# A change to a kernel

A Trainium2 kernel in raw Bass. Each change is traced through the code before it is run; then its result is given, and at the end why.

## The inputs

From the reference program:

~~~python
D_MODEL = 1024
BATCH = 1
SEQ = 1024
DEPTH = 2
DEC_BATCH = 1
DEC_SEQ = 256
PAST_LEN = 128
N_EVEN = (DEPTH + 1) // 2
N_ODD = DEPTH // 2
D_FF = 4 * D_MODEL
EPS = 1e-6
GDN_HEADS = 4
GDN_DK = 128
GDN_DV = 128
GDN_CONV = 5
GDN_CHUNK = 64
GDN_W = GDN_HEADS * GDN_DV
GDN_COLS = 4 * GDN_W + 4 * GDN_HEADS
RWKV_HEADS = 8
RWKV_N = 64
RWKV_W = RWKV_HEADS * RWKV_N
RWKV_DECAY_LORA = 64
RWKV_AAA_LORA = 64
RWKV_GATE_LORA = 128
RWKV_LN_EPS = 64e-5
RWKV_COLS = 3 * RWKV_W + 2 * RWKV_DECAY_LORA + 2 * RWKV_AAA_LORA + RWKV_GATE_LORA
P_EVEN = GDN_COLS + RWKV_COLS
MLA_HEADS = 8
MLA_Q_LORA = 256
MLA_KV_LORA = 128
MLA_NOPE = 128
MLA_ROPE = 64
MLA_V = 128
ROPE_BASE = 10000.0
Q_BLOCK = 128
P_ODD = MLA_Q_LORA + MLA_KV_LORA + MLA_ROPE
kernel_name = 'hybrid_gdn_rwkv7_mla_encoder'
~~~

The reference program's inputs, by name, type and shape:

~~~text
x_prompt: float32 [1, 1024, 1024]
x_sample: float32 [1, 256, 1024]
norm_mix_pre: float32 [2, 1024]
norm_mix_post: float32 [2, 1024]
norm_ffn_pre: float32 [2, 1024]
norm_ffn_post: float32 [2, 1024]
w_ff1: float32 [2, 1024, 4096]
w_ff2: float32 [2, 4096, 1024]
w_in_even: float32 [1, 1024, 3984]
w_out_even: float32 [1, 1024, 1024]
gdn_conv: float32 [1, 5, 1536]
gdn_A_log: float32 [1, 2, 4]
gdn_dt_bias: float32 [1, 2, 4]
gdn_o_norm: float32 [1, 128]
rwkv_mu: float32 [1, 2, 1920]
rwkv_w0: float32 [1, 2, 512]
rwkv_w2: float32 [1, 2, 64, 512]
rwkv_a0: float32 [1, 2, 512]
rwkv_a2: float32 [1, 2, 64, 512]
rwkv_g2: float32 [1, 128, 512]
rwkv_k_k: float32 [1, 512]
rwkv_k_a: float32 [1, 512]
rwkv_r_k: float32 [1, 8, 64]
rwkv_ln_g: float32 [1, 512]
rwkv_ln_b: float32 [1, 512]
w_in_odd: float32 [1, 1024, 448]
mla_q_norm: float32 [1, 256]
mla_w_q_b: float32 [1, 256, 1536]
mla_kv_norm: float32 [1, 128]
mla_w_kv_b: float32 [1, 128, 2048]
w_out_odd: float32 [1, 1024, 1024]
~~~

## The kernel

This version passes the check below. Parts that the changes do not touch are left out, as marked.

~~~python
import math
from contextlib import ExitStack
import numpy as np
import concourse.bass as bass
from concourse import mybir
F32 = mybir.dt.float32
F32R = mybir.dt.float32r
I32 = mybir.dt.int32
ACT = mybir.ActivationFunctionType
ALU = mybir.AluOpType
AX = mybir.AxisListType
P = 128
# ... lines 13 to 35 left out
LEVELS = 7
# ... lines 37 to 45 left out
        self.eng, self.sem, self.i, self.per, self.before, self.n = eng, sem, i, per, before, 0
# ... lines 47 to 73 left out
def residual_norm(nc, E, x_src, x_dst, hT, ident, gain_rows, X, g_post, g_pre, up=None, columns=None, rows_stored=None):
# ... lines 75 to 86 left out
    ps = [E.stack.enter_context(nc.psum_tensor(f"{E.tag}_ps{j}", [P, KB, P], F32)) for j in range(2)]
# ... lines 88 to 104 left out
    with nc.Block() as block:
# ... lines 106 to 176 left out
        def _(pool):
            if mixed:
                for t in range(TILES):
                    pool.wait_ge(loaded[t % AHEAD], 16 * (t // AHEAD) + 16)
                    pool.wait_ge(mix_scaled, t + 1)
                    pool.tensor_tensor(x_new(t), X[:, t, :], x_old[t % AHEAD][:, :], ALU.add).then_inc(x_updated, 1)
# ... lines 183 to 279 left out
def in_projections(nc, E, hT, columns, gates, conv_w, mu, o_norm_w, conv_dst, shift_dst, z_dst, ins, after):
    CONV, SHIFT = CONV_BLOCKS // 3, RWKV_BLOCKS // 3
    TURNS = CONV + SHIFT
    LAST = TURNS - 1
# ... lines 284 to 297 left out
    bank = E.banks(8)
# ... lines 299 to 304 left out
    z_loaded, o_norm_loaded, z_w_high, z_w_low, z_product, z_silu, z_done, ab_done = (
        E.sem(n) for n in ("z_loaded", "o_norm_loaded", "z_w_high", "z_w_low", "z_product", "z_silu", "z_done", "ab_done"))
    CREDIT = 3
    with nc.Block() as block:
# ... lines 309 to 381 left out
        def _(pe):
# ... lines 383 to 392 left out
            for t in range(TILES):
                if t == 0:
                    pe.wait_ge(copied, 9 * LAST + 2 + CREDIT)
# ... lines 396 to 400 left out
                for half in range(2):
# ... lines 402 to 405 left out
                    last.then_inc(z_product, 1)
# ... lines 407 to 421 left out
        def _(act):
# ... lines 423 to 450 left out
            turn(LAST, False, False)
            for t in range(TILES):
                act.wait_ge(z_product, 2 * t + 1)
# ... lines 454 to 456 left out
                act.wait_ge(z_product, 2 * t + 2)
                act.activation(z[t % 2][:, H:GW], bank[2 * (t % 4) + 1][:, 0:REST], ACT.Silu).then_inc(z_silu, 1)
        @block.vector
        def _(dve):
# ... lines 461 to 467 left out
            link(dve.tensor_tensor(shift_tap[:, :, 1], raw_tap[:, :, 0], raw_tap[:, :, 1], ALU.add))
            link(dve.tensor_scalar(shift_tap[:, :, 1], shift_tap[:, :, 1], -1.0, 1.0, ALU.mult, ALU.add))
            link(dve.tensor_copy(shift_tap[:, :, 0], raw_tap[:, :, 0]))
            link(dve.tensor_copy(shift_tap[:, :, 2], raw_tap[:, :, 1]))
            def mix(i, turn, tap, n_taps, link):
                reach = n_taps // 2
                for j in range(3):
# ... lines 475 to 478 left out
                    for u in range(n_taps):
# ... lines 480 to 483 left out
                        elif u < n_taps - 1:
                            link(dve.scalar_tensor_tensor(out, src, c, out, ALU.mult, ALU.add))
                        else:
                            dve.scalar_tensor_tensor(out, src, c, out, ALU.mult, ALU.add).then_inc(taps_done, 1)
# ... lines 488 to 508 left out
def feed_forward(nc, E, rows, ident, hT, acc, up, gain_rows, g_post, x_src, x_dst, stored_later=None):
    GB = 2
    GROUPS = D_FF // (GB * P)
    NQ = len(PIECES)
# ... lines 513 to 521 left out
    bank = [ups[j // 2][:, j % 2, :] for j in range(4)]
# ... lines 523 to 536 left out
    LAST = GROUPS - 1
    UP = GB * NQ
    DOWN = TILES * 2
    UNITS = [(q, b) for q in range(NQ) for b in range(GB)]
    BEFORE_FIRST = 4
    TURNS = ((4, 5), (6, 7), (8, 9))
# ... lines 543 to 552 left out
    with nc.Block() as block:
# ... lines 554 to 576 left out
        def _(pe):
# ... lines 578 to 590 left out
            def group(i, first, last_group=False):
                pe.wait_ge(w1_low, i + 1)
                for u, (q, b) in enumerate(UNITS):
# ... lines 594 to 623 left out
            group(LAST, False, True)
        @block.scalar
        def _(act):
# ... lines 627 to 629 left out
            def group(i, first, more):
                def high(u):
                    q, b = UNITS[u]
# ... lines 633 to 638 left out
                for u, (q, b) in enumerate(UNITS):
# ... lines 640 to 662 left out
            group(LAST, False, False)
            act.wait_ge(eps_set, 1)
            for t in range(TILES):
                act.wait_ge(added, DOWN * LAST + (2 * t + 2 + 4))
# ... lines 667 to 670 left out
        def _(pool):
# ... lines 672 to 680 left out
            for t in range(TILES):
                pool.wait_ge(x_loaded[t % RING], 16 * (t // RING) + 16)
                pool.wait_ge(mix_scaled, t + 1)
                pool.tensor_tensor(acc[:, t, :], acc[:, t, :], x_old[t % RING], ALU.add).then_inc(x_updated, 1)
        @block.vector
        def _(dve):
# ... lines 687 to 698 left out
            def group(i, first, last_group=False):
                def low(u):
                    q, b = UNITS[u]
# ... lines 702 to 705 left out
                for u, (q, b) in enumerate(UNITS):
# ... lines 707 to 717 left out
                for u in range(DOWN):
# ... lines 719 to 722 left out
                    else:
                        dve.tensor_tensor(a, a, out_of(u), ALU.add).then_inc(added, 1)
# ... lines 725 to 734 left out
            group(LAST, False, True)
            scale(TILES - 1)
            dve.wait_ge(mix_scaled, TILES)
def prepare_tokens(nc, E, ins, ident, eps, gates, rates, conv_fm, shift_fm, fm_both, fm_dir, tm_both, tm_dir, first):
# ... lines 739 to 758 left out
    bank = E.banks(8)
# ... lines 760 to 781 left out
    with nc.Block() as block:
# ... lines 783 to 989 left out
        def _(pool):
# ... lines 991 to 1003 left out
            for n in range(TILES):
# ... lines 1005 to 1017 left out
                link(pool.tensor_tensor(tb[j][:, 4, :], tb[j][:, 4, :], ln_b, ALU.add))
# ... lines 1019 to 1021 left out
        def _(dve):
            dve.memset(eps[:, :], EPS).then_inc(s["setup"], 1)
            dve.wait_ge(s["params"], PARAMS)
            dve.tensor_scalar(one_ka[:, :], k_a[:, :], -1.0, 1.0, ALU.mult, ALU.add).then_inc(s["setup"], 1)
            dve.wait_ge(s["rate_params"], 16 * 6)
            link = Chain(dve, s["rate_chain"])
            link(dve.tensor_tensor(rc[:, :, :], gates[:, :, 0:2 * GH], bcm(dt[:, :], TILES), ALU.add))
# ... lines 1029 to 1032 left out
            link(dve.tensor_tensor(ra[:, :, :], ra[:, :, :], rb[:, :, :], ALU.add))
# ... lines 1034 to 1042 left out
            for n in range(TILES):
# ... lines 1044 to 1049 left out
                for d in range(2):
# ... lines 1051 to 1053 left out
                    dve.tensor_tensor(k_dir, k_dir, k_rest[j][:, :, :], ALU.add).then_inc(s["k_dir"], 1)
                if n >= 2:
                    dve.wait_ge(td_stored[j], 32 * (n // 2))
                for d in range(2):
                    dve.wait_ge(s["w_product"], 2 * n + d + 1)
                    dve.tensor_tensor(td[d][j][:, :], bank[W_BANK[d]][:, :], w0[:, d * RW:(d + 1) * RW], ALU.add).then_inc(s["w_in"], 1)
# ... lines 1060 to 1062 left out
                link(dve.tensor_tensor(rksum[j][:, :, :], fd[0][j][:, 1, :, :], fd[1][j][:, 1, :, :], ALU.add))
# ... lines 1064 to 1084 left out
            link(dve.tensor_tensor(tb[j][:, 4, :], tb[j][:, 4, :], ln_b, ALU.add))
# ... lines 1086 to 1102 left out
def recurrences(nc, E, ins, ident, rates, shift_fm, fm_both, fm_dir, tm_both, tm_dir, out):
    G, GR = 6, 4
# ... lines 1105 to 1110 left out
    LAST = LEVELS - 1
# ... lines 1112 to 1118 left out
    Y = [E.sb(f"Y{j}", [P, GR, P]) for j in range(2)]
# ... lines 1120 to 1125 left out
    fd = [E.sb(f"fd{d}", [P, 2, RB, P]) for d in range(2)]
    tb = [E.sb(f"tb{d}", [P, 3, GW]) for d in range(2)]
    td = [E.sb(f"td{d}", [P, RW]) for d in range(2)]
    AR = [E.sb(f"AR{d}", [P, RB, 2, P]) for d in range(2)]
    BK = [E.sb(f"BK{d}", [P, 2, RW]) for d in range(2)]
    S_g = [E.sb(f"S_g{d}", [P, GH, P]) for d in range(2)]
    S_r = [E.sb(f"S_r{d}", [P, RB, 2, RN]) for d in range(2)]
    rest = [E.sb(f"rest{d}", [P, RB, 2]) for d in range(2)]
    head_cols = E.sb("head_cols", [P, 2])
    e_pos = [E.sb(f"e_pos{d}", [P, RB, EDGES]) for d in range(2)]
    e_neg = [E.sb(f"e_neg{d}", [P, RB, EDGES]) for d in range(2)]
    KD = [E.sb(f"KD{d}", [P, GH, P]) for d in range(2)]
    grow, decay = E.sb("grow", [P, GH, P]), [E.sb(f"decay{d}", [P, GH, P]) for d in range(2)]
    B = [e[:, :, :].rearrange("p h n -> p (h n)")[:, 0:GR * P].rearrange("p (h n) -> p h n", n=P) for e in e_pos]
    BT, KT = [f[:, 0, :, :] for f in fd], [f[:, 1, :, :] for f in fd]
    R = [gNM[:, :, :], gY[:, :, :]] + [NM[g // 2 - 1][:, :, (g % 2) * RN:(g % 2 + 1) * RN] for g in range(2, G)]
    U = [X[g][:, :, 0:width[g]] for g in range(G)]
    first_inverse = [gB[:, :, :], B[0], B[1]]
    inc_cols = [slice(1, EDGES), slice(0, P)]
    exc_cols = [slice(0, P), slice(1, EDGES)]
    start_col, end_col = [0, P], [P, 0]
    both_levels = E.sb("both_levels", [P, LEVELS, P])
    first_level = E.sb("first_level", [P, P])
    incl = [E.sb(f"incl{d}", [P, P]) for d in range(2)]
    excl = [E.sb(f"excl{d}", [P, P]) for d in range(2)]
    outside = [E.sb(f"outside{d}", [P, P]) for d in range(2)]
    sums = [E.sb(f"sums{d}", [P, EDGES]) for d in range(2)]
    keep = [E.sb(f"keep{d}", [P, TILES]) for d in range(2)]
    ones = E.sb("ones", [P, P])
    ps = E.stack.enter_context(nc.psum_tensor(f"{E.tag}_ps", [P, 8, 512], F32))
    RQ = Q - 1
    UNITS = LAST * RQ
    X_UNITS = UNITS - RQ
    SUM_CONSTS, SHIFT_CONSTS, CONSTS, CLEARED = 16 * 3, 16 * 4, 16 * 6, 12
    DVE_TILES = 7
    PER_DVE, DVE_BEFORE = 33, 11
    names = ("sum_consts", "shift_consts", "consts", "cleared", "g_rows", "g_sums", "g_shift", "g_decay", "gram", "gram_used", "w_sums", "w_exp",
# ... lines 1163 to 1169 stand in the diff
    s = {n: E.sem(n) for n in names}
    ar_in = [E.sem(f"ar_in{d}") for d in range(2)]
    dir_in = [E.sem(f"dir_in{d}") for d in range(2)]
    gdn_in = [E.sem(f"gdn_in{d}") for d in range(2)]
    v_in = [E.sem(f"v_in{d}") for d in range(2)]
    def nth(per, i, o, k):
        return per * i + (per * o + k)
    def head_of(half, slot):
        return 4 * half + 2 * (slot % 2) + slot // 2
    def tile(d, i, o=0):
        return i + o if d == 0 else i * -1 + (TILES - 1 - o)
    def heads(ap, n=P):
        return ap.rearrange("p (h n) -> p h n", n=n)
    def pairs_view(b):
        return ps[:, b:b + 2, :].rearrange("p b (h a n) -> p (b h) a n", h=2, a=2)
    def edges_view(b):
        return ps[:, b:b + 2, 0:2 * EDGES].rearrange("p b (h n) -> p b h n", n=EDGES)
    def by_bank(e):
        return e[:, :, :].rearrange("p (b h) n -> p b h n", h=2)
    def pair_slots(b, pair):
        return ps[:, b, 0:4 * RN].rearrange("p (a b n) -> p b a n", a=2, n=RN)[:, pair, :, :]
    def rate(name, d, t):
        return bc(rates[name][d][:, bass.ds(t, 1), :].rearrange("p o h -> p (o h)"), P)
    def unit(u):
        m, q = divmod(u, RQ)
        return m + 1, q + 1
    def in_halves(ap, m):
        return ap.rearrange("p h (a b n) -> p (h a) b n", b=2, n=1 << m)
    def mixed_halves(pair, m, first, h=None):
        n, rows = 1 << m, pair[:, :, :, :]
        at, blocks = (0, GR * P // (2 * n)) if h is None else (h * P, P // (2 * n))
        step = GR * P if first == 0 else -GR * P
        return bass.AP(rows.tensor, rows.offset + first * GR * P + at, [rows.ap[0], [2 * n, blocks], [step + n, 2], [1, n]])
    def x_halves(q, m, h=None):
        return mixed_halves(Xp[q], m, 1, h)
    def xt_halves(q, m):
        return mixed_halves(XTp[q], m, 0)
# ... lines 1207 to 1215 left out
    with nc.Block() as block:
# ... lines 1217 to 1271 left out
        def _(pe):
# ... lines 1273 to 1295 left out
            def gy(i, o, v):
                m = v + 1
                pe.wait_ge(s["g_masked"], nth(LAST, i, o, m))
# ... lines 1299 to 1301 left out
                else:
                    pe.wait_ge(s["gx_joined"], nth(LAST - 1, i, o, v))
                for h in range(GR):
                    last = pe.matmul(ps[:, 1, h * P:(h + 1) * P], gNM[:, h, :], x_halves(0, m, h), start=True, stop=True)
                last.then_inc(s["gy_product"], 1)
            def gz(i, o, v):
                m = v + 1
                pe.wait_ge(s["g_inner_out"], nth(LAST, i, o, m))
                pe.wait_ge(s["gy_out"], nth(LAST, i, o, m))
                if m < LAST:
# ... lines 1312 to 1316 left out
                last.then_inc(s["gzt_product"], 1)
            def turn(i, n, d, src):
                if n > 0:
                    pe.wait_ge(s["turned_out"], 4 * i + n)
                for k in range(RB):
                    last = pe.transpose(ps[:, 0, k * P:(k + 1) * P], src[d][:, k, :], ident[:, :])
                last.then_inc(s["turned"], 1)
            def pairs(b, src, made, d, half):
                for h in range(GR):
                    head = head_of(half, h)
                    base = RN * (head % 2)
                    last = pe.matmul(ps[:, b + h // 2, (h % 2) * 256:(h % 2) * 256 + 256],
                                     src[d][base:base + RN, head // 2, :], AR[d][base:base + RN, head // 2, :, :],
                                     start=True, stop=True)
                last.then_inc(s[made], 1)
            def b_pairs(i, n):
                d, half = B_ORDER[n]
                if n < 2:
                    pe.wait_ge(s["ar_ready"], 2 * i + n + 1)
                else:
                    pe.wait_ge(s["b_masked"], 4 * i + n - 1)
                    pe.wait_ge(s["b_pairs_used"], 4 * i + n - 1)
                pairs(4 + 2 * (n % 2), BT, "b_pairs", d, half)
            def first(i, q):
                pe.wait_ge(s["first_made"], 2 * i + q)
                for h in range(GR):
                    last = pe.transpose(ps[:, 3 - q, h * P:(h + 1) * P], first_inverse[q][:, h, :], ident[:, :])
                last.then_inc(s["first_turned"], 1)
            def y(i, u):
                m, q = unit(u)
                pe.wait_ge(s["masked"], UNITS * i + u + 1)
                if m == 1:
                    pe.wait_ge(s["x_first"], 2 * i + q)
                    pe.wait_ge(s["ones_set"], 4 * i + 4)
                else:
                    pe.wait_ge(s["x_joined"], X_UNITS * i + u - RQ + 1)
                for h in range(GR):
                    last = pe.matmul(ps[:, u % 2, h * P:(h + 1) * P], NM[u % 2][:, h, :], x_halves(q, m, h),
# ... lines 1355 to 1372 stand in the diff
                last.then_inc(s["zt_product"], 1)
            def g_right(i):
                pe.wait_ge(s["k_pairs_used"], 4 * i + 1)
                for d in range(2):
                    for h in range(GR):
                        last = pe.matmul(ps[:, 4 + d, h * P:(h + 1) * P], fb[d][:, 0, h, :], S_g[d][:, h, :],
                                         start=True, stop=True)
                    last.then_inc(s["g_right"], 1)
            def g_solve(i, d):
                pe.wait_ge(s["gxt_joined"], LAST * i + LAST)
                pe.wait_ge(s["g_right_out"], 2 * i + d + 1)
                for h in range(GR):
                    last = pe.matmul(ps[:, 4 + d, h * P:(h + 1) * P], XT[d][:, h, :], R[d][:, h, :], start=True, stop=True)
                last.then_inc(s["g_solved"], 1)
            def g_outs(i, d):
                pe.wait_ge(s["g_u"], 2 * i + d + 1)
                if d == 0:
                    pe.wait_ge(s["k_pairs_used"], 4 * i + 2)
                    pe.wait_ge(s["kdec"], 2 * i + 2)
                for h in range(GR):
                    pe.matmul(ps[:, 4 + d, h * P:(h + 1) * P], fb[d][:, 1, h, :], S_g[d][:, h, :], start=True, stop=True)
                for h in range(GR):
                    last = pe.matmul(ps[:, 6 + d, h * P:(h + 1) * P], A_o[d][:, h, :], U[d][:, h, :], start=True, stop=True)
                last.then_inc(s["g_outs"], 1)
            def g_state(i):
                for d in range(2):
                    pe.wait_ge(s["g_outs_used"], 2 * i + d + 1)
                    for h in range(GR):
                        last = pe.matmul(ps[:, 6 + d, h * P:(h + 1) * P], KD[d][:, h, :], U[d][:, h, :],
                                         start=True, stop=True)
                    last.then_inc(s["g_state"], 1)
            def right(i, g):
                d, half = direction[g], g % 2
                for pair in range(2):
                    pe.matmul(pair_slots(g + 2, pair), AR[d][:, 2 * half + pair, 0, :], S_r[d][:, 2 * half + pair, :, :],
                              start=True, stop=False)
                    for h in (pair, 2 + pair):
                        head = head_of(half, h)
# ... lines 1411 to 1427 left out
                        pe.matmul(o, A_o[g][:, h, :], U[g][:, h, :], start=False, stop=False)
                        pe.matmul(o, A_ov[g][:, h, :], tb[d][:, 2, head * RN:(head + 1) * RN], start=False,
                                  stop=(h == 2 + pair))
                for pair in range(2):
                    k = 2 * half + pair
                    o = ps[:, g + 2, 256 + pair * P:256 + (pair + 1) * P].rearrange("p (a n) -> p a n", a=2)
                    pe.matmul(o, BK[d][:, 0, k * P:(k + 1) * P], U[g].rearrange("p (a b) n -> p b a n", a=2)[:, pair, :, :],
                              start=True, stop=False)
                    last = pe.matmul(o, BK[d][:, 1, k * P:(k + 1) * P],
                                     tb[d][:, 2, k * P:(k + 1) * P].rearrange("p (a n) -> p a n", a=2),
                                     start=False, stop=True)
                last.then_inc(s["outs"], 1)
            def one_turn(i, more):
                gz(i, 0, 3)
                pe.wait_ge(s["k_rows"], 2 * i + 1)
                turn(i, 1, 0, KT)
                gy(i, 0, 4)
                b_pairs(i, 0)
                gz(i, 0, 4)
                pe.wait_ge(s["b_rows"], 2 * i + 2)
                turn(i, 2, 1, BT)
                b_pairs(i, 1)
                gy(i, 0, 5)
                b_pairs(i, 2)
                pe.wait_ge(s["k_rows"], 2 * i + 2)
                turn(i, 3, 1, KT)
                gz(i, 0, 5)
                b_pairs(i, 3)
                pe.wait_ge(s["b_masked"], 4 * i + 3)
                pe.wait_ge(s["b_pairs_used"], 4 * i + 3)
                pairs(4, KT, "k_pairs", *K_ORDER[0])
                pe.wait_ge(s["gx_joined"], (LAST - 1) * i + LAST - 1)
                first(i, 1)
                pe.wait_ge(s["b_masked"], 4 * i + 4)
                pe.wait_ge(s["b_pairs_used"], 4 * i + 4)
                pairs(6, KT, "k_pairs", *K_ORDER[1])
                first(i, 2)
# ... lines 1465 to 1477 stand in the diff
                        g_outs(i, u - 3)
                    elif u == 5:
                        g_state(i)
                        if more:
                            g_sums(i, 1, 0)
                    elif u == 6 and more:
                        g_sums(i, 1, 1)
                    elif u == 7 and more:
                        pe.wait_ge(s["g_state_used"], 2 * i + 2)
                        gram(i, 1, 0)
                    elif u == 8 and more:
                        pe.wait_ge(s["g_shift"], 2 * i + 4)
                        gram(i, 1, 1)
                    elif u == 9:
                        if more:
                            pe.wait_ge(s["gram_used"], 2 * i + 3)
                        else:
                            pe.wait_ge(s["g_state_used"], 2 * i + 2)
                        pairs(6, KT, "k_pairs", *K_ORDER[2])
                    elif u == 10:
# ... lines 1498 to 1503 stand in the diff
                pe.wait_ge(s["k_pairs_used"], 4 * i + 4)
                for d in range(2):
                    pe.wait_ge(v_in[d], 16 * i + 16)
                for g in range(2, G):
                    right(i, g)
                pe.wait_ge(s["xt_joined"], UNITS * i + UNITS)
                solve(i, 2)
                solve(i, 3)
                if more:
                    gy(i, 1, 0)
                solve(i, 4)
                solve(i, 5)
                if more:
                    gz(i, 1, 0)
                outs(i, 2)
                if more:
                    gy(i, 1, 1)
                outs(i, 3)
                if more:
                    gz(i, 1, 1)
                outs(i, 4)
                if more:
                    gy(i, 1, 2)
                    pe.wait_ge(s["outs_used"], 4 * i + 2)
                    w_sums(i, 1, 0)
                    gz(i, 1, 2)
                outs(i, 5)
                if more:
                    gy(i, 1, AHEAD)
                    pe.wait_ge(s["b_rows"], 2 * i + 3)
                    turn(i + 1, 0, 0, BT)
                    pe.wait_ge(s["outs_used"], 4 * i + 4)
                    w_sums(i, 1, 1)
            g_sums(0, 0, 0)
            gram(0, 0, 0)
            g_sums(0, 0, 1)
            pe.wait_ge(s["g_shift"], 2)
# ... lines 1541 to 1555 left out
        def _(act):
# ... lines 1557 to 1570 left out
                act.activation(fixed_columns(Xp[0], 0), ident_columns(), ACT.Copy).then_inc(s["g_ones_set"], 1)
                act.activation(fixed_columns(XTp[0], 1), ident_columns(), ACT.Copy).then_inc(s["g_ones_set"], 1)
            def g_xt_first(i, o):
                act.wait_ge(s["g_first_made"], nth(1, i, o, 1))
                act.activation(xt_halves(0, 0), in_halves(gB[:, :, :], 0), ACT.Copy).then_inc(s["g_xt_first"], 1)
            def g_x_first(i, o):
                act.wait_ge(s["g_first_turned"], nth(1, i, o, 1))
                act.activation(x_halves(0, 0), in_halves(heads(ps[:, 0, :]), 0), ACT.Copy).then_inc(s["g_x_first"], 1)
            def g_inner(i, o, v):
                m = v + 1
                if v == 0:
                    act.wait_ge(s["g_xt_first"], nth(1, i, o, 1))
                    act.wait_ge(s["g_x_first"], nth(1, i, o, 1))
                    act.wait_ge(s["g_ones_set"], nth(2, i, o, 2))
                else:
                    act.wait_ge(s["gxt_joined"], nth(LAST, i, o, v))
                act.activation(in_halves(gB[:, :, :], m), xt_halves(0, m), ACT.Copy).then_inc(s["g_inner_out"], 1)
            def g_y(i, o, v):
                act.wait_ge(s["gy_product"], nth(LAST, i, o, v + 1))
                act.activation(gY[:, :, :], heads(ps[:, 1, :]), ACT.Copy).then_inc(s["gy_out"], 1)
            def turned(i, n, d, part):
                act.wait_ge(s["turned"], 4 * i + n + 1)
                act.activation(BK[d][:, part, :], ps[:, 0, :], ACT.Copy).then_inc(s["turned_out"], 1)
            def xt_first(i, q):
                act.wait_ge(s["first_made"], 2 * i + q)
                act.activation(xt_halves(q, 0), in_halves(first_inverse[q], 0), ACT.Copy).then_inc(s["xt_first"], 1)
            def x_first(i, q):
                act.wait_ge(s["first_turned"], 2 * i + q)
                act.activation(x_halves(q, 0), in_halves(heads(ps[:, 3 - q, :]), 0), ACT.Copy).then_inc(s["x_first"], 1)
            def inner(i, u):
                m, q = unit(u)
                if m == 1:
                    act.wait_ge(s["xt_first"], 2 * i + q)
                    act.wait_ge(s["first_turned"], 2 * i + q)
                    act.wait_ge(s["ones_set"], 4 * i + 4)
                else:
                    act.wait_ge(s["xt_joined"], UNITS * i + u - RQ + 1)
                act.activation(in_halves(B[u % 2], m), xt_halves(q, m), ACT.Copy).then_inc(s["inner_out"], 1)
# ... lines 1609 to 1614 stand in the diff
            def u_copy(i, g):
                act.wait_ge(s["solved"], 4 * i + g - 1)
                act.activation(U[g], heads(ps[:, g + 2, 0:4 * RN], RN), ACT.Copy).then_inc(s["u"], 1)
            def one_turn(i, more):
                turned(i, 1, 0, 1)
                g_inner(i, 0, 4)
                g_y(i, 0, 4)
                turned(i, 2, 1, 0)
                g_inner(i, 0, 5)
                g_y(i, 0, 5)
                turned(i, 3, 1, 1)
                xt_first(i, 1)
                x_first(i, 1)
                inner(i, 0)
                x_first(i, 2)
# ... lines 1630 to 1638 stand in the diff
                        act.wait_ge(s["g_state"], 2 * i + 2)
                        g_ones()
                if more:
                    g_xt_first(i, 1)
                right_copy(i, 2)
                if more:
                    g_x_first(i, 1)
                for g in range(3, G):
                    right_copy(i, g)
                u_copy(i, 2)
                u_copy(i, 3)
                if more:
                    g_inner(i, 1, 0)
                    g_y(i, 1, 0)
                u_copy(i, 4)
                u_copy(i, 5)
                if more:
                    g_inner(i, 1, 1)
                    xt_ones()
                    g_y(i, 1, 1)
                    g_inner(i, 1, 2)
                    g_y(i, 1, 2)
                    w_exp(i, 1, 0)
                    act.wait_ge(s["outs"], 4 * i + 3)
                    x_ones(1)
                    g_inner(i, 1, AHEAD)
                    act.wait_ge(s["outs"], 4 * i + 4)
                    x_ones(2)
                    g_y(i, 1, AHEAD)
                    turned(i + 1, 0, 0, 0)
                    w_exp(i, 1, 1)
            g_ones()
            xt_ones()
            for q in range(1, Q):
                x_ones(q)
            for d in range(2):
                decay_exp(0, 0, d)
            for d in range(2):
# ... lines 1677 to 1686 left out
        def _(pool):
# ... lines 1688 to 1696 left out
            def g_first(i, o):
                pool.wait_ge(s["gram_used"], nth(2, i, o, 2))
                pool.tensor_tensor(NTc[0][:, :, :], NTc[0][:, :, :], gY[:, :, :], ALU.add).then_inc(s["g_merged"], 1)
# ... lines 1700 to 1703 left out
                pool.tensor_tensor(gB[:, :, :], gB[:, :, :], bcm(ident[:, :], GR), ALU.add).then_inc(s["g_first_made"], 1)
# ... lines 1705 to 1709 left out
            def g_mask(i, o, v):
                if v > 0:
                    pool.wait_ge(s["gy_product"], nth(LAST, i, o, v))
                pool.tensor_tensor(gNM[:, :, :], NTc[0][:, :, :], bcm(both_levels[:, v + 1, :], GR),
                                   ALU.mult).then_inc(s["g_masked"], 1)
            def mask(i, u):
                m, q = unit(u)
                if u >= 2:
                    pool.wait_ge(s["y_product"], UNITS * i + u - 1)
                pool.tensor_tensor(NM[u % 2][:, :, :], NTc[q][:, :, :], bcm(both_levels[:, m, :], GR),
                                   ALU.mult).then_inc(s["masked"], 1)
            def kdec(i, d):
                pool.wait_ge(gdn_in[d], 32 * i + 32)
                pool.sem_inc(s["pool_tick"], 1)
                pool.tensor_tensor(KD[d][:, :, :], heads(tb[d][:, 0, :]), rate("exp_rest", d, tile(d, i)),
                                   ALU.mult).then_inc(s["kdec"], 1)
            def one_turn(i, more):
# ... lines 1727 to 1742 left out
                for u in range(9, UNITS):
# ... lines 1744 to 1758 left out
            pool.tensor_tensor(first_level[:, :], both_levels[:, 0, :], ident[:, :], ALU.add).then_inc(s["level_made"], 1)
# ... lines 1760 to 1765 left out
            pool.wait_ge(s["zt_product"], UNITS * TILES)
        @block.vector
        def _(dve):
            dve.memset(out[:, 0:DVE_TILES, :], 0.0).then_inc(s["cleared"], 1)
            dve.wait_ge(s["shift_consts"], SHIFT_CONSTS)
            def shift(link, i, o, d):
                t = tile(d, i, o)
                dve.wait_ge(s["g_sums"], nth(2, i, o, d + 1))
                link(dve.tensor_tensor(decay[d][:, :, :], heads(ps[:, 4 + d, :]), rate("G", d, t), ALU.subtract))
                dve.tensor_tensor(decay[d][:, :, :], decay[d][:, :, :], bcm(outside[d][:, :], GH),
                                  ALU.add).then_inc(s["g_shift"], 1)
# ... lines 1777 to 1786 left out
            def gx(i, o, v):
                m = v + 1
                if m < LAST:
                    dve.wait_ge(s["gz_product"], nth(LAST - 1, i, o, m))
                    x = x_halves(0, m)
                    dve.tensor_tensor(x, x, in_halves(heads(ps[:, 2, :]), m), ALU.add).then_inc(s["gx_joined"], 1)
                dve.wait_ge(s["gzt_product"], nth(LAST, i, o, m))
                x = xt_halves(0, m)
                dve.tensor_tensor(x, x, in_halves(heads(ps[:, 3, :]), m), ALU.add).then_inc(s["gxt_joined"], 1)
            def b_rows(i, o, d):
                dve.wait_ge(s["w_exp"], nth(2, i, o, d + 1))
                dve.wait_ge(dir_in[d], nth(32, i, o, 32))
                dve.tensor_tensor(BT[d], BT[d], e_neg[d][:, :, inc_cols[d]], ALU.mult).then_inc(s["b_rows"], 1)
            def k_rows(d):
                dve.tensor_tensor(KT[d], KT[d], e_neg[d][:, :, inc_cols[d]], ALU.mult).then_inc(s["k_rows"], 1)
            def ar(link, i, d):
                dve.wait_ge(ar_in[d], 32 * i + 32)
                link(dve.scalar_tensor_tensor(AR[d][:, :, 0, :], fb[d][:, 2, :, :], -1.0, e_pos[d][:, :, exc_cols[d]],
                                              ALU.mult, ALU.mult))
                dve.tensor_tensor(AR[d][:, :, 1, :], rr[d][:, :, :], e_pos[d][:, :, inc_cols[d]],
                                  ALU.mult).then_inc(s["ar_ready"], 1)
            def b_masks(link, i, n):
                d, half = B_ORDER[n]
                g = 2 + 2 * d + half
                dve.wait_ge(s["b_pairs"], 4 * i + n + 1)
                v = pairs_view(4 + 2 * (n % 2))
                if d == 1:
                    dve.wait_ge(s["b_masked"], 4 * i + n)
                dve.copy_predicated(NTc[1 + half][:, :, :], bcm(excl[d][:, :].bitcast(I32), GR),
                                    v[:, :, 0, :]).then_inc(s["b_masked"], 1)
                dve.tensor_tensor(A_o[g][:, :, :], v[:, :, 1, :], bcm(incl[d][:, :], GR), ALU.mult).then_inc(s["b_pairs_used"], 1)
            def k_masks(link, i, n):
                d, half = K_ORDER[n]
                g = 2 + 2 * d + half
                dve.wait_ge(s["k_pairs"], 4 * i + n + 1)
                v = pairs_view((4, 6, 6, 4)[n])
                link(dve.tensor_tensor(A_v[g][:, :, :], v[:, :, 0, :], bcm(excl[d][:, :], GR), ALU.mult))
                dve.tensor_tensor(A_ov[g][:, :, :], v[:, :, 1, :], bcm(incl[d][:, :], GR), ALU.mult).then_inc(s["k_pairs_used"], 1)
# ... lines 1825 to 1836 stand in the diff
            def g_right(link, i, d):
                dve.wait_ge(s["g_right"], 2 * i + d + 1)
                link(dve.tensor_tensor(R[d], heads(ps[:, 4 + d, :]), rate("exp_G", d, tile(d, i)), ALU.mult))
                dve.tensor_tensor(R[d], heads(tb[d][:, 1, :]), R[d], ALU.subtract).then_inc(s["g_right_out"], 1)
            def g_u(i, d):
                dve.wait_ge(s["g_solved"], 2 * i + d + 1)
                dve.tensor_tensor(U[d], heads(ps[:, 4 + d, :]), rate("beta", d, tile(d, i)), ALU.mult).then_inc(s["g_u"], 1)
            def g_outs(link, i, d):
                t = tile(d, i)
                dve.wait_ge(s["g_outs"], 2 * i + d + 1)
                o = out[:, bass.ds(t, 1), 0:GW].rearrange("p o (h n) -> p (o h) n", n=P)
                link(dve.tensor_tensor(R[d], heads(ps[:, 4 + d, :]), rate("exp_G", d, t), ALU.mult))
                link(dve.tensor_tensor(o, o, R[d], ALU.add))
                dve.tensor_tensor(o, o, heads(ps[:, 6 + d, :]), ALU.add).then_inc(s["g_outs_used"], 1)
            def g_state(link, i, d):
                dve.wait_ge(s["g_state"], 2 * i + d + 1)
                link(dve.tensor_tensor(S_g[d][:, :, :], S_g[d][:, :, :], rate("exp_last", d, tile(d, i)), ALU.mult))
                dve.tensor_tensor(S_g[d][:, :, :], S_g[d][:, :, :], heads(ps[:, 6 + d, :]), ALU.add).then_inc(s["g_state_used"], 1)
            def outs(link, i, g):
                d, half = direction[g], g % 2
                dve.wait_ge(s["outs"], 4 * i + g - 1)
                o = out[:, bass.ds(tile(d, i), 1), GW + half * 4 * RN:GW + (half + 1) * 4 * RN].rearrange(
                    "p o (b a n) -> p (o a) b n", a=2, n=RN)
                state = S_r[d][:, 2 * half:2 * half + 2, :, :].rearrange("p k a n -> p (k a) n")
                link(dve.tensor_tensor(state, state, heads(ps[:, g + 2, 256:512], RN), ALU.add))
                dve.tensor_tensor(o, o, ps[:, g + 2, 0:4 * RN].rearrange("p (a b n) -> p a b n", a=2, n=RN),
                                  ALU.add).then_inc(s["outs_used"], 1)
                link(dve.tensor_tensor(state, state, bc(rest[d][:, 2 * half:2 * half + 2, :].rearrange("p k a -> p (k a)"), RN),
                                       ALU.mult))
            def one_turn(i, more):
                link = Chain(dve, s["dve_chain"], i, PER_DVE, DVE_BEFORE)
                ar(link, i, 1)
                gx(i, 0, 4)
                b_masks(link, i, 0)
                for d in range(2):
                    rests(i, d)
                k_rows(1)
                b_masks(link, i, 1)
                b_masks(link, i, 2)
                gx(i, 0, 5)
                b_masks(link, i, 3)
                k_masks(link, i, 0)
                for d in range(2):
                    flat = S_r[d][:, :, :, :].rearrange("p k a n -> p k (a n)")
                    scaled = dve.tensor_tensor(flat, flat, bc(e_neg[d][:, :, start_col[d]], P), ALU.mult)
                    if d == 0:
                        link(scaled)
# ... lines 1884 to 1890 stand in the diff
                    elif u < 3:
                        g_u(i, u - 1)
                    elif u < 5:
                        g_outs(link, i, u - 3)
                    elif u == 5:
                        g_state(link, i, 0)
                        if more:
                            shift(link, i, 1, 0)
                    elif u == 6:
                        g_state(link, i, 1)
                        if more:
                            shift(link, i, 1, 1)
                    elif u < 9:
                        if more:
# ... lines 1905 to 1910 stand in the diff
                outs(link, i, 3)
                if more:
                    gx(i, 1, 1)
                outs(link, i, 4)
                if more:
                    gx(i, 1, 2)
                    b_rows(i, 1, 0)
                    k_rows(0)
                    ar(link, i + 1, 0)
                outs(link, i, 5)
                dve.wait_ge(s["outs_used"], 4 * i + 4)
                if more:
                    gx(i, 1, AHEAD)
                    b_rows(i, 1, 1)
                    link.done()
            link = Chain(dve, s["dve_chain"])
            for d in range(2):
                shift(link, 0, 0, d)
            for d in range(2):
                gram(link, 0, 0, d)
            b_rows(0, 0, 0)
            k_rows(0)
            b_rows(0, 0, 1)
            for v in range(AHEAD):
                gx(0, 0, v)
            ar(link, 0, 0)
            gx(0, 0, AHEAD)
            assert link.n == DVE_BEFORE, link.n
            dve.wait_ge(s["consts"], CONSTS)
            dve.wait_ge(s["cleared"], CLEARED)
            for i in range(TILES):
                one_turn(i, i + 1 < TILES)
def gate_and_project(nc, E, ins, ident, mix, z_tm, tm_both, w_out, x_src, x_dst, g_post, g_pre, up):
    CHUNKS = 4
    PER = KB // CHUNKS
    FIRST = 3
    RING = 3
    gpost, gpre = E.sb("gpost", [P, D]), E.sb("gpre", [P, D])
# ... lines 1949 to 1963 left out
    ps = [E.stack.enter_context(nc.psum_tensor(f"{E.tag}_ps{j}", [P, 2, 512], F32)) for j in range(4)]
# ... lines 1965 to 1988 left out
    with nc.Block() as block:
# ... lines 1990 to 2101 left out
        def _(pool):
# ... lines 2103 to 2109 left out
            def add(t):
                pool.wait_ge(x_loaded[t % RING], 16 * (t // RING) + 16)
                pool.wait_ge(mix_scaled, t + 1)
                pool.tensor_tensor(x_row[t % RING], mix[:, t, :], x_row[t % RING], ALU.add).then_inc(x_updated, 1)
            scale(0)
            scale(1)
            for t in range(TILES + 1):
                if t >= 1:
                    add(t - 1)
# ... lines 2119 to 2121 left out
        def _(dve):
            link = Chain(dve, dve_chain)
            def centre(t):
                j, orr = t % 2, heads_r(t)
                link(dve.tensor_reduce(mean[j][:, :], orr, AX.X, ALU.add))
                link(dve.tensor_scalar(mean[j][:, :], mean[j][:, :], 1.0 / RN, None, ALU.mult))
                dve.tensor_tensor(orr, orr, bc(mean[j][:, :], RN), ALU.subtract).then_inc(centred, 1)
            def sums(t):
# ... lines 2130 to 2133 left out
                link(dve.tensor_reduce(stat[j][:, 0:GH], sq[j][:, 0:GW].rearrange("p (h n) -> p h n", n=GD), AX.X, ALU.add))
                dve.tensor_reduce(stat[j][:, GH:], sq[j][:, GW:].rearrange("p (h n) -> p h n", n=RN), AX.X,
                                  ALU.add).then_inc(summed, 1)
            def normalize(t):
# ... lines 2138 to 2144 left out
                dve.tensor_tensor(of_r, of_r, gb[j][:, 1, :], ALU.add).then_inc(used_r, 1)
# ... lines 2146 to 2191 left out
def latents(nc, E, ins, hT, spare, ql, kvl, kvlT, krA, krB, tables, row_scale, raw_weights):
# ... lines 2193 to 2209 left out
    bank = E.banks(8)
# ... lines 2211 to 2218 left out
    NQ = len(PIECES)
# ... lines 2220 to 2227 left out
    with nc.Block() as block:
# ... lines 2229 to 2323 left out
        def _(dve):
# ... lines 2325 to 2328 left out
            def rope(q):
# ... lines 2330 to 2336 left out
                dve.tensor_tensor(rot[:, 0:n], term[0][:, 0:n], term[1][:, 0:n], ALU.add).then_inc(turned, 1)
# ... lines 2338 to 2398 left out
def attend(nc, E, ins, ident, ql, kvl, kvlT, krA, krB, tables, row_scale, raw_weights, out):
    NQ = len(PIECES)
# ... lines 2401 to 2403 left out
    GROUPS = ALL // GROUP
# ... lines 2405 to 2416 left out
    ps = E.stack.enter_context(nc.psum_tensor(f"{E.tag}_ps", [P, 8, 512], F32))
# ... lines 2418 to 2450 left out
    with nc.Block() as block:
# ... lines 2452 to 2661 left out
        def _(pool):
            def turn_queries(g, q):
# ... lines 2664 to 2667 left out
                pool.tensor_tensor(rot[:, 0:n], term[0][:, 0:n], term[1][:, 0:n], ALU.add).then_inc(qr_turned, 1)
# ... lines 2669 to 2766 left out
def project_latent(nc, E, ins, ident, mix, w_out, x, g_post, g_pre, up):
# ... lines 2768 to 2778 left out
    ps = [E.stack.enter_context(nc.psum_tensor(f"{E.tag}_ps{j}", [P, 2, 512], F32)) for j in range(4)]
# ... lines 2780 to 2794 left out
    with nc.Block() as block:
# ... lines 2796 to 2879 left out
        def _(pool):
            for t in range(TILES):
                pool.wait_ge(loaded[t % RING], 16 * (t // RING) + 16)
                pool.wait_ge(mix_scaled, t + 1)
                pool.tensor_tensor(x_row[t % RING][:, :], mix[:, t, :], x_row[t % RING][:, :], ALU.add).then_inc(x_updated, 1)
# ... lines 2885 to 2938 left out
        ident = top.sb("ident", [P, P])
# ... lines 2940 to 3057 left out
~~~

## The check

Each version is built for the chip and then run in the instruction-level simulator with its race detector on. The run must end, and the outputs must be finite and agree with the reference within bounds. A version can fail by a data race, a semaphore race, a deadlock, NaN or inf, wrong values, a read of memory that it has not written, or a refusal by the build. The simulator fills memory that was never written with NaN and refuses most reads of bytes that still belong to an earlier tile. The race detector takes semaphore waits and drains, with what follows from them, as order. Queue order serves between TensorE's matmuls and transposes, except in the row-tile case below; on another engine it does not order a compute instruction's write after an earlier compute instruction's read, whatever the distance. It also counts as data races, when nothing orders them, two engines on one PSUM bank and 32-partition quadrant, reads included; two matmuls from different row tiles of one tiling mode into one bank and quadrant; and two Pool instructions in which different Q7 cores both read or both write the same 16 partitions, the cores being counted from each operand's start partition. A wait on an engine's compute instruction covers its earlier compute instructions. Most reads of SBUF or PSUM bytes last written under another tensor's name are refused, padding included.

## Change 1, to the kernel above

~~~diff
--- before.py
+++ after.py
@@ -1163,7 +1163,7 @@
              "b_rows", "k_rows", "ar_ready", "turned", "turned_out", "b_pairs", "b_pairs_used", "k_pairs", "k_pairs_used",
              "rest_made", "level_made", "b_masked", "first_made", "first_turned", "x_first", "xt_first", "ones_set",
              "g_merged", "g_first_masked", "g_first_made", "g_first_turned", "g_x_first", "g_xt_first", "g_ones_set",
-             "masked", "y_product", "inner_out", "y_out", "z_product", "zt_product", "x_joined", "xt_joined",
+             "masked", "y_product", "inner_out", "y_out", "z_product", "z_copied", "zt_product", "x_joined", "xt_joined",
              "g_masked", "gy_product", "g_inner_out", "gy_out", "gz_product", "gzt_product", "gx_joined", "gxt_joined",
              "kdec", "g_right", "g_right_out", "g_solved", "g_u", "g_outs", "g_outs_used", "g_state", "g_state_used",
              "state_scaled", "right", "right_out", "solved", "u", "outs", "outs_used", "dve_chain", "act_chain", "pool_tick")
@@ -1355,18 +1355,28 @@
                                      start=True, stop=True)
                 last.then_inc(s["y_product"], 1)
             def z(i, u):
-                m, q = unit(u)
                 pe.wait_ge(s["inner_out"], UNITS * i + u + 1)
                 pe.wait_ge(s["y_out"], UNITS * i + u + 1)
-                if m < LAST:
-                    if u > 0:
-                        pe.wait_ge(s["x_joined"], X_UNITS * i + u)
-                    for h in range(GR):
-                        last = pe.matmul(ps[:, 2, h * P:(h + 1) * P], B[u % 2][:, h, :], Y[u % 2][:, h, :],
-                                         start=True, stop=True)
-                    last.then_inc(s["z_product"], 1)
+                if u > 0:
+                    pe.wait_ge(s["x_joined"], X_UNITS * i + u)
+                    pe.wait_ge(s["z_copied"], X_UNITS * i + u)
+                for h in range(GR):
+                    last = pe.matmul(ps[:, 2, h * P:(h + 1) * P], B[u % 2][:, h, :], Y[u % 2][:, h, :],
+                                     start=True, stop=True)
+                last.then_inc(s["z_product"], 1)
+            def z_turn(i, u):
+                pe.wait_ge(s["z_copied"], X_UNITS * i + u + 1)
                 if u > 0:
                     pe.wait_ge(s["xt_joined"], UNITS * i + u)
+                else:
+                    pe.wait_ge(s["gxt_joined"], LAST * i + LAST)
+                for h in range(GR):
+                    last = pe.transpose(ps[:, 3, h * P:(h + 1) * P], Y[u % 2][:, h, :], ident[:, :])
+                last.then_inc(s["zt_product"], 1)
+            def zt_last(i, u):
+                pe.wait_ge(s["inner_out"], UNITS * i + u + 1)
+                pe.wait_ge(s["y_out"], UNITS * i + u + 1)
+                pe.wait_ge(s["xt_joined"], UNITS * i + u)
                 for h in range(GR):
                     last = pe.matmul(ps[:, 3, h * P:(h + 1) * P], Y[u % 2][:, h, :], B[u % 2][:, h, :],
                                      start=True, stop=True)
@@ -1465,13 +1475,16 @@
                 pe.wait_ge(s["turned_out"], 4 * i + 4)
                 y(i, 0)
                 g_right(i)
-                pe.wait_ge(s["gxt_joined"], LAST * i + LAST)
                 z(i, 0)
                 y(i, 1)
+                z_turn(i, 0)
                 for u in range(1, UNITS):
                     if u + 1 < UNITS:
                         y(i, u + 1)
-                    z(i, u)
+                    if u < X_UNITS:
+                        z(i, u)
+                    else:
+                        zt_last(i, u)
                     if u < 3:
                         g_solve(i, u - 1)
                     elif u < 5:
@@ -1498,6 +1511,8 @@
                         if more:
                             pe.wait_ge(s["gram_used"], 2 * i + 4)
                         pairs(4, KT, "k_pairs", *K_ORDER[3])
+                    if u < X_UNITS:
+                        z_turn(i, u)
                 if more:
                     g_first(i, 1)
                 pe.wait_ge(s["state_scaled"], i + 1)
@@ -1609,6 +1624,9 @@
             def y_copy(i, u):
                 act.wait_ge(s["y_product"], UNITS * i + u + 1)
                 act.activation(Y[u % 2][:, :, :], heads(ps[:, u % 2, :]), ACT.Copy).then_inc(s["y_out"], 1)
+            def z_copy(i, u):
+                act.wait_ge(s["z_product"], X_UNITS * i + u + 1)
+                act.activation(Y[u % 2][:, :, :], heads(ps[:, 2, :]), ACT.Copy).then_inc(s["z_copied"], 1)
             def right_copy(i, g):
                 act.wait_ge(s["right"], 4 * i + g - 1)
                 act.activation(R[g], heads(ps[:, g + 2, 0:4 * RN], RN), ACT.Copy).then_inc(s["right_out"], 1)
@@ -1630,9 +1648,13 @@
                 y_copy(i, 0)
                 xt_first(i, 2)
                 for u in range(UNITS):
-                    if u > 0:
-                        inner(i, u)
-                        y_copy(i, u)
+                    if u + 1 < UNITS:
+                        if u == 0:
+                            z_copy(i, u)
+                        y_copy(i, u + 1)
+                        if 0 < u < X_UNITS:
+                            z_copy(i, u)
+                        inner(i, u + 1)
                     if more and u in (6, 7):
                         decay_exp(i, 1, u - 6)
                     if more and u == 8:
@@ -1825,12 +1847,13 @@
             def rests(i, d):
                 dve.scalar_tensor_tensor(rest[d][:, :, :], bc(e_pos[d][:, :, end_col[d]], 2), keep[d][:, bass.ds(i, 1)],
                                          bcm(head_cols[:, :], RB), ALU.mult, ALU.mult).then_inc(s["rest_made"], 1)
-            def joins(i, u):
+            def x_join(i, u):
                 m, q = unit(u)
-                if m < LAST:
-                    dve.wait_ge(s["z_product"], X_UNITS * i + u + 1)
-                    x = x_halves(q, m)
-                    dve.tensor_tensor(x, x, in_halves(heads(ps[:, 2, :]), m), ALU.add).then_inc(s["x_joined"], 1)
+                dve.wait_ge(s["z_product"], X_UNITS * i + u + 1)
+                x = x_halves(q, m)
+                dve.tensor_tensor(x, x, in_halves(heads(ps[:, 2, :]), m), ALU.add).then_inc(s["x_joined"], 1)
+            def xt_join(i, u):
+                m, q = unit(u)
                 dve.wait_ge(s["zt_product"], UNITS * i + u + 1)
                 x = xt_halves(q, m)
                 dve.tensor_tensor(x, x, in_halves(heads(ps[:, 3, :]), m), ALU.add).then_inc(s["xt_joined"], 1)
@@ -1884,7 +1907,10 @@
                 scaled.then_inc(s["state_scaled"], 1)
                 k_masks(link, i, 1)
                 for u in range(UNITS):
-                    joins(i, u)
+                    if u < X_UNITS:
+                        x_join(i, u)
+                    else:
+                        xt_join(i, u)
                     if u == 0:
                         for d in range(2):
                             g_right(link, i, d)
@@ -1905,6 +1931,8 @@
                             gram(link, i, 1, u - 7)
                     elif u < 11:
                         k_masks(link, i, u - 7)
+                    if u < X_UNITS:
+                        xt_join(i, u)
                 if more:
                     gx(i, 1, 0)
                 outs(link, i, 2)
~~~

### Trace

1. The hunks, in order.
 - Names: one semaphore is added, `z_copied`.
 - PE `z`: split into three. `z` writes PSUM bank 2 for every unit it runs on. `z_turn` transposes `Y[u % 2]` into bank 3. `zt_last` keeps the old second product into bank 3.
 - PE loop: the `gxt_joined` wait moves from before `z(i, 0)` into `z_turn(0)`, and `z_turn(0)` follows `y(1)`. Later units call `z` for u < X_UNITS and `zt_last` otherwise.
 - PE loop tail: `z_turn(i, u)` runs after the extras of each unit with u < X_UNITS.
 - ACT: new `z_copy`, bank 2 into `Y[u % 2]`, increments `z_copied`.
 - ACT loop: `y_copy` and `inner` now run for u + 1, with `z_copy(u)` among them.
 - DVE: `joins` splits into `x_join` (bank 2) and `xt_join` (bank 3).
 - DVE loop, two hunks: `x_join(u)` (or `xt_join(u)` for the last units) before the extras, and `xt_join(u)` after them for u < X_UNITS.

2. Numbers. `LEVELS = 7` gives LAST = 6. `unit` and `first_inverse` (three entries, q = 1, 2) agree with Q = 3, so RQ = 2, UNITS = 12, X_UNITS = 10. Units 0 to 9 have m = 1 to 5 and units 10 and 11 have m = 6 = LAST. The test `u < X_UNITS` therefore equals the old `m < LAST`.

3. Arithmetic. Does the transpose give the old second product? A matmul computes lhsT.T @ rhs. Bank 2 receives Z = B.T @ Y, and the old bank 3 received Y.T @ B = Z.T. `z_copy` puts Z into `Y`, and `pe.transpose(ps[:, 3, ...], Y[u % 2][:, h, :], ident[:, :])` gives Z.T per 128-wide head. The operands have the form of `first`: an SBUF source, the identity and a PSUM output. ACT may read PSUM and write SBUF. The values agree.

4. Reuse of `Y`. Is `Y[u % 2]` replaced too early? `z_copy(u)` waits `z_product` at 10i+u+1, so `z(u)` has read it. `z_turn(u)` waits `z_copied` at 10i+u+1. The next writer is `y_copy(u+2)`, which waits `y_product` at 12i+u+3. PE issues `y(u+2)` in iteration u+1, after `z_turn(u)` of iteration u, and matmuls complete in program order. For u = 0: `y(2)` is issued in iteration 1, after `z_turn(0)`. For u = 5: `y(7)` comes in iteration 6, after `z_turn(5)`. For u = 9: `y(11)` comes in iteration 10, after `z_turn(9)`. Closed by the `y_product` wait.

5. Reuse of `B`. `inner(u+1)` overwrites the slot that `z(u-1)` read. It waits `xt_joined` at 12i+u, which is `xt_join(u-1)`, which follows `z_turn(u-1)`, which PE issues after `z(u-1)`. `inner(11)`, in ACT iteration 10, waits for 12i+10, `xt_join(9)`. `inner(1)` waits on `xt_first` and `first_turned` as before. Closed.

6. Bank 3. `z_turn(0)` waits `gxt_joined` at 6i+6, so `gx(i, 0, 5)` is done reading. `z_turn(u)` waits `xt_joined` at 12i+u, and `zt_last(10)` waits 12i+10. No writer meets a reader there. The moved wait was not needed by `z(0)`, which no longer writes bank 3; bank 2's earlier reader `gx(i, 0, 4)` is covered by the `gx_joined` wait before `first(i, 1)`.

7. Bank 2, PE against its readers. `z(u)` waits `x_joined` at 10i+u and `z_copied` at 10i+u, so both readers of unit u-1 are finished. For u = 0 the previous user is `first(i, 1)`, read by `x_first(1)`, and `y(0)` waits for that. This pair is closed.

8. Bank 2, reader against reader. Does anything separate ACT from DVE there? ACT executes
 `act.wait_ge(s["z_product"], X_UNITS * i + u + 1)` and reads `heads(ps[:, 2, :])`.
 DVE executes `dve.wait_ge(s["z_product"], X_UNITS * i + u + 1)` and reads `in_halves(heads(ps[:, 2, :]), m)`.
 Both cover all 128 partitions of bank 2, and both are released by the same increment. For order, ACT would need a wait reaching `x_joined` of unit u before `z_copy(u)`, or DVE one reaching `z_copied`.

9. Search for such an order, u = 0, i = 0. ACT before `z_copy(0)`: `inner(0)`, `x_first(2)`, `y_copy(0)`, `xt_first(2)`; none depends on `x_join(0)`. DVE before `x_join(0)`: `k_masks(link, i, 1)`, which waits on `k_pairs`; nothing depends on `z_copy(0)`. Middle, u = 5: `y_copy(6)` precedes `z_copy(5)` and waits for `y(6)`, whose `x_joined` wait is 10i+5, the join of unit 4 only. DVE before `x_join(5)` has `xt_join(4)` and the unit-4 extras `g_outs`. Last, u = 9: `y_copy(10)` depends on `x_join(8)`, and DVE has finished `xt_join(8)`, which needs `z_copy(8)` only. No chain joins the two reads of the same unit.

10. Effect. The Trainium skill's PSUM page says any pairing of two different engines on one bank and 32-partition quadrant raises `PSUM_COLLISION`, ScalarE read with VectorE read included. The stated check counts this pairing as a data race. The earlier kernel had one reader of bank 2 per product, `joins`; the new copy is the second reader.

11. Deadlock, in case it comes first. Within iteration u, PE runs `y(u+1)`, `z(u)`, extras, `z_turn(u)`; DVE runs `x_join(u)`, extras, `xt_join(u)`; ACT runs `y_copy(u+1)`, `z_copy(u)`, `inner(u+1)`. `z(u)` needs `inner(u)` and `y_copy(u)`, both in ACT iteration u-1. `inner(u+1)` needs `xt_join(u-1)`. `g_solve(0)` at u = 1 needs `g_right_out`, made at DVE u = 0. `g_state` at u = 5 needs `g_outs_used` from DVE u = 4, and `gram(1, 1)` at u = 8 needs `g_shift` from DVE u = 6. At u = 10, `zt_last(10)` needs `inner(10)` from ACT u = 9. No cycle appears in the printed lines. `z_copied` rises 10 per turn, from ACT alone, matching its thresholds.

12. Weighing. Arithmetic, buffer reuse and progress hold. The fault is the unordered ACT and DVE pair reading bank 2, present in the first unit of the first turn and in ten units every turn. The forecast is a data race reported as a PSUM bank conflict between `z_copy` and `x_join`.

Verdict before the run: it fails with a data race (chance of passing: 4 in 100).

### Result

The version failed with a data race.

~~~text
PsumBankConflict: PSUM bank conflict (core 0): Activation READ(scan_ps) and the earlier DVE READ(scan_ps) both use PSUM bank 2, partitions 0-31, and nothing orders them: the earlier instruction is DVE instruction #362 and engine Activation is only synchronized with DVE instructions through #357.
Prior Instruction I-12264 : DVE TensorTensor wait:S[scan_z_product]>=1 out=[dt.float32@scan_X1_set+512:[[1024, 128], [4, 128], [-510, 2], [1, 2]]] in=[dt.float32@scan_X1_set+512:[[1024, 128], [4, 128], [-510, 2], [1, 2]], dt.float32@scan_ps_set+1024:[[4096, 128], [1, 512]]] op=AluOpType.add  update:S[scan_x_joined]++1
Current Instruction I-10098 : ACT Activation wait:S[scan_z_product]>=1 out=[dt.float32@scan_Y0_set:[[512, 128], [1, 512]]] in=[dt.float32@scan_ps_set+1024:[[4096, 128], [1, 512]], 0, 1, 0] func=ActivationFunctionType.Copy  update:S[scan_z_copied]++1
~~~

## Trying a fix

Steps 8 and 9 found this: ACT I-10098 is `z_copy`, DVE #362 (I-12264) is `x_join`, both waiting `z_product` >= 1 on bank 2; ACT knows DVE only through #357. `z_copy` must wait for `x_joined` of its own unit, which also covers later bank 2 writes through `z_copied`.

~~~diff
--- before.py
+++ after.py
@@ -1627,4 +1627,5 @@
             def z_copy(i, u):
                 act.wait_ge(s["z_product"], X_UNITS * i + u + 1)
+                act.wait_ge(s["x_joined"], X_UNITS * i + u + 1)
                 act.activation(Y[u % 2][:, :, :], heads(ps[:, 2, :]), ACT.Copy).then_inc(s["z_copied"], 1)
             def right_copy(i, g):
~~~

`x_joined` rises ten per turn, so 10i+u+1 names `x_join(u)`, and each `z_copy(u)` now reads bank 2 after it. The new risk is a cycle: `x_join(u)` needs `z(u)` and earlier DVE work, which needs only `z_copy(u-1)` and, from `u` = 8, decay work of earlier ACT iterations. No semaphore or storage is added. A second fault hidden behind the first, in left-out lines, is the remaining risk, but a pass is likely. Chance of passing: 88 in 100.

The patched version passed the check.

The pass confirms that `x_joined` before `z_copy` cures the fault without deadlock; the version was not run on a chip. It gives up overlap of `x_join(u)` with `z_turn(u)`; the overlap with `z_copy(u)` was the fault itself. "must wait" is too strong: `x_join` waiting for `z_copied` also gives order. "needs only `z_copy(u-1)`" is false: `z(u)` waits for `inner_out` and `y_out` too. Both come from ACT instructions that stand before `z_copy(u)`, so they close no cycle. The decay dependency is a guess at left-out lines.

## Why change 1 failed

The deciding rule, from the check's text and the PSUM page, treats two engines on one bank and quadrant as a conflict even when both only read. Before the change, `joins` was the sole reader of these products in bank 2, so ordering PE against DVE was enough. The page measured ScalarE-read with VectorE-read raising the error on 20/20 executes, mostly with wrong data, when the streams overlapped. This kernel on a chip: not run.

The trace in hindsight. The forecast of the failure was right; steps 8 and 9 decide it, and both hold. Recounted: UNITS = 6 · 2 = 12 and X_UNITS = 12 − 2 = 10, so ten units a turn carry the pair. The failing run reported the first unit only. The patched version keeps the transposing scheme, the reuse of `Y` and `B`, and the loop order of steps 3 to 6 and 11, and its pass supports those closures. With the patch, `z_copied` implies `x_joined` of the same unit, so the `x_joined` wait in `z` is redundant but harmless. Step 2 inferred Q = 3 from `first_inverse`, as its definition is left out.

To carry over. When a PSUM product gains a second consumer on another engine, and both consumers touch the same bank and 32-partition quadrant, check that something orders the two reads against each other, not only each against the matmul. This holds even if they read different columns; two waits on the same semaphore value order nothing between the readers.
